# A change to a kernel

A Trainium2 kernel in raw Bass. Each change is traced through the code before it is run; then its result is given, and at the end why.

## The inputs

From the reference program:

~~~python
D_MODEL = 2048
BATCH = 1
SEQ = 256
DEPTH = 1
MIX_WIDTH = D_MODEL
ATTN_WIDTH = MIX_WIDTH // 2
SSM_WIDTH = MIX_WIDTH - ATTN_WIDTH
ATTN_HEAD_DIM = 128
ATTN_HEADS = ATTN_WIDTH // ATTN_HEAD_DIM
MOBA_BLOCK = 256
MOBA_TOPK = 3
Q_CHUNK = 32
SSM_HEAD_DIM = 64
SSM_HEADS = SSM_WIDTH // SSM_HEAD_DIM
SSM_GROUPS = 2
SSM_HEADS_PER_GROUP = SSM_HEADS // SSM_GROUPS
SSM_STATE = 128
SSM_CONV = 4
SSD_CHUNK = 128
XBC_WIDTH = SSM_WIDTH + 2 * SSM_GROUPS * SSM_STATE
IN_COLS = 3 * ATTN_WIDTH + SSM_WIDTH + XBC_WIDTH + SSM_HEADS
SPLIT_POINTS = (ATTN_WIDTH, 2 * ATTN_WIDTH, 3 * ATTN_WIDTH,
                3 * ATTN_WIDTH + SSM_WIDTH, 3 * ATTN_WIDTH + SSM_WIDTH + XBC_WIDTH)
D_FF = 5632
FFN_CONV = 3
EPS = 1e-6
ATTN_WIDTH_2 = D_MODEL // 2
HEAD_DIM_ATTN = 128
N_HEADS_ATTN = ATTN_WIDTH_2 // HEAD_DIM_ATTN
DILATION_PATTERNS = ((128, 1), (512, 4), (2048, 16))
RET_WIDTH = D_MODEL // 2
N_HEADS_RET = 4
RET_V_DIM = RET_WIDTH // N_HEADS_RET
RET_CHUNK = 128
def setup_inputs(seed=0):
    out = dict(first_inputs(seed))
    for name, value in second_inputs(seed + 1).items():
        if name != "x":
            out[name + "_2"] = value
    return out
def setup_inputs(seed=0):
    import zlib
    import numpy as np
    out = dict(_drawn_inputs(seed))
    spreads = {}
    factors = {'norm1_w': 2.876,
     'q_norm_w': 8.0,
     'k_norm_w': 8.0,
     'ssm_conv_b': 3.1,
     'ssm_norm_w': 4.646,
     'norm2_w': 4.511,
     'ffn_conv_b': 4.483,
     'norm_gain_2': 8.0,
     'b_ada_2': 4.977,
     'ret_decay_logit_f_2': 21.984,
     'final_gain_2': 23.03,
     'ret_decay_logit_b_2': 26.032}
    for name, (base, spread) in spreads.items():
        noise = np.random.default_rng([zlib.crc32(name.encode()), seed]).standard_normal(out[name].shape)
        drawn = base * np.exp(spread * noise) if base else spread * noise
        out[name] = __import__('jax').numpy.asarray(drawn.astype(out[name].dtype))
    for name, factor in factors.items():
        out[name] = (out[name] * factor).astype(out[name].dtype)
    return out
~~~

## The kernel

This version passes the check below. Parts that the changes do not touch are left out, as marked.

~~~python
from contextlib import ExitStack
import concourse.bass as bass
from concourse import mybir
F32 = mybir.dt.float32
F32R = mybir.dt.float32r
ALU = mybir.AluOpType
ACT = mybir.ActivationFunctionType
AX_X = mybir.AxisListType.X
P = 128
S = 256
D = 2048
DT = D // P
EPS = 1e-6
SCALE = float(P) ** -0.5
HEADS = 8
# ... lines 16 to 19 left out
RAW = 8
SPLIT = 4
# ... lines 22 to 24 left out
B_OUT2 = B_IN2 + 14
BLOCKS = B_OUT2 + 4
G_IN, G_OUT, G_FF = 0, 11, 15
# ... lines 28 to 37 stand in the diff
def head_tile(low, high, h):
    return low + h if h < 4 else high + h - 4
X_PARTS = ((0, 2), (2, 4), (4, 8), (8, 12), (12, 16))
COLS = dict(norm1=16, norm2=16, ssm_norm=8, q_norm=1, k_norm=1, gain2=16, final=16, b_ada=48,
            d_skip=8, ssm_conv=12 * 5, ffn_conv=88 * 4, dt_bias=1, a_log=1, decay=8, eps=1)
# ... lines 43 to 46 left out
N_PARAMS = _n
# ... lines 48 to 50 left out
def build(nc, xT, weights, w_dt, w_ada, c_rows, params, const1, const2, rows, outT):
    ctx = ExitStack()
    with ctx:
        at = [(nc.sbuf_base + 127) // 128 * 128]
        def place(name, shape, dtype=F32, offset=None):
            size = 4
            for n in shape[1:]:
                size *= n
            if offset is None:
                offset = at[0]
                at[0] += (size + 31) // 32 * 32
            t = nc.alloc_sbuf_tensor_at(name, shape, dtype, offset=offset)
            return t, offset + (size + 31) // 32 * 32
        def sem(name):
            return ctx.enter_context(nc.semaphore(name))
        X, _ = place("X", [P, DT, S])
        raw, _ = place("raw", [P, RAW, 1024])
        whi, _ = place("whi", [P, SPLIT, 1024], F32R)
        wlo, _ = place("wlo", [P, SPLIT, 1024], F32R)
        at[0] += 192
        gh, _ = place("gh", [P, DT, S], F32R)
        at[0] += 0
        gl, _ = place("gl", [P, DT, S], F32R)
        at[0] += 192
        prm, _ = place("prm", [P, N_PARAMS])
        cst, _ = place("cst", [P, 3 * P + 32])
        rb, _ = place("rb", [P, S])
        small, _ = place("small", [P, 512])
        modT, _ = place("modT", [P, 48])
        ones, ident, tri, ident32 = cst[:, 0:P], cst[:, P:2 * P], cst[:, 2 * P:3 * P], cst[:, 3 * P:]
        ada_at = at[0]
        ada_w, _ = place("ada_w", [P, 2, D])
        c_act, _ = place("c_act", [P, D])
        area = at[0]
        QKVZ, o = place("QKVZ", [P, 32, S], offset=area)
        U, o = place("U", [P, 12, S + 3], offset=o)
        mask, o = place("mask", [P, 3 * P], offset=o)
        conv_acc, _ = place("conv_acc", [P, 4, S], offset=o)
        SB1, o = place("SB1", [P, 2, 2, S], offset=o)
        PTS1, o = place("PTS1", [P, 2, 2, S], offset=o)
# ... lines 91 to 100 stand in the diff
        DTW, o = place("DTW", [P, 6, S + 8], offset=o)
        XD, o = place("XD", [P, 2, D // 2], offset=late)
        CB, o = place("CB", [P, 2, 3, P], offset=o)
        assert o <= area + 1024 * 32
        SQY = [buf[:, :, :, :].rearrange("p a b s -> p (a b) s") for buf in (PTS1, SB1)]
        YB = VS1[:, :, :, :].rearrange("p a b s -> p a (b s)")
        UG, o = place("UG", [P, 4, S + 2], offset=area)
        UV, o = place("UV", [P, 4, S + 2], offset=o)
        CG, o = place("CG", [P, 4, S], offset=o)
        CV, o = place("CV", [P, 4, S], offset=o)
        ah, o = place("ah", [P, 4, S], F32R, offset=o)
        al, o = place("al", [P, 4, S], F32R, offset=o)
# ... lines 113 to 115 left out
        TH, _ = place("TH", [P, 8, S], offset=area)
# ... lines 117 to 125 left out
        SQX4, _ = place("SQX4", [P, 2, 4, S], offset=ada_at)
        PS = ctx.enter_context(nc.psum_tensor("PS", [P, 8, 512], F32))
        def col(name, i=0, n=1):
            return prm[:, AT[name] + i:AT[name] + i + n]
# ... lines 130 to 149 left out
        s_evac = sem("s_evac")
# ... lines 151 to 160 left out
        s_nsq, s_nr, s_nrt, s_qk = sem("s_nsq"), sem("s_nr"), sem("s_nrt"), sem("s_qk")
        s_vt, s_sc, s_pt, s_pv = sem("s_vt"), sem("s_sc"), sem("s_pt"), sem("s_pv")
        s_vs, s_exp, s_pts, s_ahi, s_alo = sem("s_vs"), sem("s_exp"), sem("s_pts"), sem("s_ahi"), sem("s_alo")
        s_sb, s_nm, s_pn, s_gated = sem("s_sb"), sem("s_nm"), sem("s_pn"), sem("s_gated")
        s_ac, s_at, s_nb, s_cb, s_cbm = sem("s_ac"), sem("s_at"), sem("s_nb"), sem("s_cb"), sem("s_cbm")
        s_xt, s_xd, s_z = sem("s_xt"), sem("s_xd"), sem("s_z")
        s_r, s_e, s_ex, s_m, s_y, s_yo = sem("s_r"), sem("s_e"), sem("s_ex"), sem("s_m"), sem("s_y"), sem("s_yo")
        s_ysq, s_ysum, s_yrt, s_yn = sem("s_ysq"), sem("s_ysum"), sem("s_yrt"), sem("s_yn")
# ... lines 169 to 184 left out
        def _(sp):
# ... lines 186 to 200 left out
        def _(pool):
# ... lines 202 to 204 left out
            pool.dma_start(EM[:, :, :, :].rearrange("p h k l -> p (h k l)"),
                           rows.rearrange("h l -> (h l)").unsqueeze(0).to_broadcast([P, SSM_HEADS * 3 * P])
# ... lines 207 to 213 stand in the diff
                for b in range(2):
                    pool.wait_ge(s_ada, i * 2 + (b - 1))
# ... lines 216 to 222 left out
        def _(act):
            links = [0]
            def link(ins):
                links[0] += 1
                ins.then_inc(s_act, 1)
                act.wait_ge(s_act, links[0])
# ... lines 229 to 236 left out
            def squares(k, c, buf):
# ... lines 238 to 241 left out
                if c < 3 or k < 2:
                    act.activation(buf[:, (c > 0) * 1, :, :], X[:, 4 * c:4 * c + 4, :], ACT.Square).then_inc(s_sq, 1)
                    return
                for t in range(4):
                    act.wait_ge(s_tile, 4 * (k - 2) + t + 1)
                    act.activation(near_tile(k, t), X[:, 12 + t, :], ACT.Square).then_inc(s_sq, 1)
                    if t == 0:
                        act.activation(small[:, 241:242], col("eps"), ACT.Sqrt).then_inc(s_warm, 1)
                    if k == 3 and t < 3:
                        gained(12 + t, SQUARES[k] + 4 + t)
            def gained(t, squared):
                act.wait_ge(s_sq, squared)
                act.activation(X[:, t, :], X[:, t, :], ACT.Copy, scale=col("final", t)).then_inc(s_gain, 1)
            def root(k, n):
                act.wait_ge(s_ss, k + 1)
                act.activation(rb[:, :], PS[:, 4, 0:S], ACT.Sqrt, bias=col("eps"), scale=1.0 / n).then_inc(s_root, 1)
            def column_root(k):
                act.wait_ge(s_ss, k + 1)
                act.activation(rcol[:, k - 2, :], PS[:, 2 * late_par[k - 2], 0:2], ACT.Sqrt, bias=col("eps"),
                               scale=1.0 / D).then_inc(s_rcol, 1)
            def scaled_hi(name, first, end):
                for t in range(first, end):
                    act.activation(gh[:, t, :], X[:, t, :], ACT.Copy, scale=col(name, t)).then_inc(s_gh, 1)
# ... lines 265 to 267 left out
            act.activation(small[:, 240:241], col("eps"), ACT.Copy).then_inc(s_warm, 1)
            for u in range(DT // 2):
# ... lines 270 to 272 left out
                for t in (2 * u, 2 * u + 1):
                    act.activation(gh[:, t, :], X[:, t, :], ACT.Copy, scale=col("norm1", t)).then_inc(s_gh, 1)
# ... lines 275 to 280 left out
            def ssm_base(g, t):
                act.wait_ge(s_evac, G_IN + g + 3)
# ... lines 283 to 285 left out
                act.activation(conv_acc[:, t, :], U[:, 4 * g + t, 3:3 + S], ACT.Identity,
                               bias=col("ssm_conv", w), scale=col("ssm_conv", w + 4)).then_inc(s_base, 1)
            def ssm_silu(g):
                act.wait_ge(s_tap, 12 * (g + 1))
                act.activation(U[:, 4 * g:4 * g + 4, 3:3 + S], conv_acc[:, :, :], ACT.Silu).then_inc(s_silu, 1)
            def gate_silu(buf, at, evac, signal):
                act.wait_ge(s_evac, evac)
                act.activation(buf[:, at:at + 4, :], buf[:, at:at + 4, :], ACT.Silu).then_inc(signal, 1)
            def head_squares(h):
                if h == 0:
# ... lines 296 to 314 stand in the diff
                    act.activation(VS[:, h % 2, :, :], PS[:, 7, 0:S].rearrange("p (c d) -> p c d", c=2),
                                   ACT.Copy).then_inc(s_vs, 1)
                if step == 1:
                    act.wait_ge(s_nm, H + 1)
                    for b in range(2):
                        k = 2 * (h % 2) + b
# ... lines 321 to 327 stand in the diff
                    if layer:
                        act.activation(PTS[:, h % 2, :, :], PS[:, 5, :].rearrange("p (c d) -> p c d", c=2),
                                       ACT.Copy).then_inc(s_pts, 1)
# ... lines 331 to 349 stand in the diff
                act.activation(gh[:, 2 * k:2 * k + 2, :], buf[:, src:src + 2, :], ACT.Copy).then_inc(s_gh, 1)
            def slot1(n):
# ... lines 352 to 364 left out
                if n == 10:
                    act.wait_ge(s_sp, 1)
                    act.activation(DTW[:, 2, :], DTW[:, 1, :], ACT.Exp, scale=-1.0).then_inc(s_spe, 1)
                    act.activation(small[:, 168:169], col("a_log"), ACT.Exp).then_inc(s_spe, 1)
# ... lines 369 to 381 left out
                if n == 41:
                    gate_silu(QKVZ, Z + 4, G_IN + 5 + 2, s_z)
# ... lines 384 to 387 left out
                for g in range(2):
                    if n == 53 + g:
                        act.wait_ge(s_yo, 16)
                        act.activation(SQY[g], QKVZ[:, Z + 4 * g:Z + 4 * g + 4, :], ACT.Square).then_inc(s_ysq, 1)
                    if n == 56 + g:
# ... lines 393 to 409 stand in the diff
            for s in range(32):
                split(B_OUT, LEAD + s)
                slot1(IN_SLOTS + s)
                if s in (13, 15, 23, 31):
                    c = (13, 15, 23, 31).index(s)
                    act.wait_ge(s_evac, G_OUT + c + 3)
# ... lines 416 to 418 left out
            scaled_hi("norm2", 12, DT)
            def ffn_base(i, val):
                src, dst = (UV, CV) if val else (UG, CG)
                for t in range(4):
                    k = (i * 4 + t + (FF_TILES if val else 0)) * 4 + AT["ffn_conv"]
                    act.activation(dst[:, t, :], src[:, t, 2:2 + S], ACT.Identity, bias=prm[:, bass.ds(k, 1)],
                                   scale=prm[:, bass.ds(k + 3, 1)]).then_inc(s_fbase, 1)
# ... lines 426 to 434 left out
            act.wait_ge(s_evac, G_FF + 1 + 2)
# ... lines 436 to 438 left out
            act.wait_ge(s_evac, G_FF + 2 + 2)
            ffn_base(0, True)
            def ffn(i):
# ... lines 442 to 451 left out
                act.wait_ge(s_evac, grp + 3)
# ... lines 453 to 456 left out
                act.wait_ge(s_evac, grp + 4)
# ... lines 458 to 468 left out
            for d in range(4):
                if d < 3:
                    split(B_IN2 - 1, LEAD + 2 * d)
                    split(B_IN2 - 1, LEAD + 2 * d + 1)
                    act.wait_ge(s_evac, G_IN2 - 4 + d + 3)
                squares(2, d, SQX2)
            column_root(2)
            for t in range(DT):
                act.wait_ge(s_h, t + 1)
                act.activation(gh[:, t, :], TH[:, t % 8, :], ACT.Identity, bias=modT[:, t:t + 1]).then_inc(s_gh, 1)
# ... lines 479 to 481 left out
            def slot2(n):
# ... lines 483 to 486 left out
                if n in (36, 38, 40, 42):
# ... lines 488 to 492 left out
                    for k in range(2):
                        act.activation(E12[:, k, :, :], c2[:, 2 + k, :, :], ACT.Exp,
                                       scale=small[:, 248 + 4 * k + r:249 + 4 * k + r]).then_inc(s_de, 1)
                for r in range(RET_HEADS):
                    step = n - (RET0 + 2 * r)
# ... lines 498 to 503 left out
                    if step == 3:
# ... lines 505 to 507 left out
                        act.activation(SQR[:, r % 2, :, :], QB[:, VR2 + 2 * r:VR2 + 2 * r + 2, :], ACT.Square
                                       ).then_inc(s_rsq, 1)
                    if step == 5:
                        act.wait_ge(s_rsum, r + 1)
                        act.activation(VS2[:, r % 2, :, :], PS[:, 7, 0:S].rearrange("p (c d) -> p c d", c=2), ACT.Sqrt,
                                       bias=col("eps"), scale=1.0 / S).then_inc(s_rrt, 1)
                if 0 <= n - (IN2_SLOTS - 8) < 6:
# ... lines 515 to 522 stand in the diff
                if n % 8 == 7:
                    g = n // 8
                    act.wait_ge(s_used, 8 * B_IN2 + n + 1 + SPLIT)
                    act.activation(QB[:, 4 * g:4 * g + 4, :], acc_tiles((G_IN2 + g) % 2), ACT.Copy).then_inc(s_evac, 1)
                slot2(n)
            for s in range(32):
# ... lines 529 to 531 left out
                if s in (13, 15, 23, 31):
                    c = (13, 15, 23, 31).index(s)
                    if c < 3:
                        act.wait_ge(s_evac, G_OUT2 + c + 3)
# ... lines 536 to 543 left out
        def _(dve):
            links = [0]
            def link(ins):
                links[0] += 1
                ins.then_inc(s_dve, 1)
                dve.wait_ge(s_dve, links[0])
# ... lines 550 to 557 left out
            def finished(last, grp):
                dve.wait_ge(s_used, last + 1 + SPLIT)
                dve.wait_ge(s_evac, grp + 2)
            def add_to_x(last, grp, par, first):
                finished(last, grp)
                x = X[:, first:first + 4, :]
                dve.tensor_tensor(x, acc_tiles(par), x, ALU.add).then_inc(s_evac, 1)
# ... lines 565 to 656 left out
            def spread_x(j):
                dve.wait_ge(s_xt, j + 1)
                if j == 0:
                    dve.wait_ge(s_dts, 2)
                for c in range(2):
                    dve.tensor_tensor(XD[:, c, P * j:P * j + P].rearrange("p (h d) -> p h d", h=2),
                                      PS[:, 4 + j % 2, P * c:P * c + P].rearrange("p (h d) -> p h d", h=2),
                                      small[:, 16 + 16 * c + 2 * j:18 + 16 * c + 2 * j].unsqueeze(2).to_broadcast([P, 2, 64]),
                                      ALU.mult).then_inc(s_xd, 1)
# ... lines 666 to 685 left out
            def ssm_out(j):
# ... lines 687 to 690 left out
                dve.scalar_tensor_tensor(YB[:, j % 2, :], U[:, j, 3:3 + S], col("d_skip", j), PS[:, 6 + j % 2, 0:S],
                                         ALU.mult, ALU.add).then_inc(s_yo, 1)
                dve.wait_ge(s_yo, 2 * j + 1)
                dve.tensor_tensor(QKVZ[:, Z + j, :], YB[:, j % 2, :], QKVZ[:, Z + j, :], ALU.mult).then_inc(s_yo, 1)
            def ssm_norm(g):
                dve.wait_ge(s_yrt, g + 1)
                link(dve.reciprocal(YB[:, g, :], YB[:, g, :]))
                for t in range(4):
                    y = QKVZ[:, Z + 4 * g + t, :]
                    dve.scalar_tensor_tensor(y, y, col("ssm_norm", 4 * g + t), YB[:, g, :], ALU.mult, ALU.mult
# ... lines 701 to 710 stand in the diff
                SB = SB2 if layer else SB1
                if step == 0:
                    if layer:
                        if h >= 2:
                            dve.wait_ge(s_pt, H - 1)
# ... lines 716 to 723 stand in the diff
                    if layer:
                        dve.scalar_tensor_tensor(SB[:, h % 2, :, :], PS[:, 4, :].rearrange("p (c d) -> p c d", c=2),
# ... lines 726 to 735 left out
                if step == 1:
                    k = 2 * (h % 2)
                    dve.wait_ge(s_exp, 2 * H + 2)
                    link(dve.reciprocal(small[:, 8 + k:10 + k], small[:, 4 + k:6 + k]))
# ... lines 740 to 746 stand in the diff
                    if h >= 4:
# ... lines 748 to 761 stand in the diff
                dve.wait_ge(s_gh, before + k + 1)
                dve.tensor_tensor(gl[:, 2 * k:2 * k + 2, :], buf[:, src:src + 2, :], gh[:, 2 * k:2 * k + 2, :].bitcast(F32),
                                  ALU.subtract).then_inc(s_gl, 1)
            def slot1(n):
# ... lines 766 to 777 left out
                if 0 <= g < 3 and 1 <= j < 5:
                    ssm_taps(g, j - 1)
# ... lines 780 to 786 stand in the diff
                if 34 <= n < 34 + SSM_HEADS:
                    decay(n - 34)
# ... lines 789 to 792 left out
                if n in (54, 55):
                    dve.wait_ge(s_ysq, n - 53)
                    y = SQY[n - 54]
                    link(dve.tensor_tensor(y[:, 0:2, :], y[:, 0:2, :], y[:, 2:4, :], ALU.add))
# ... lines 797 to 811 stand in the diff
                dve.wait_ge(s_adaw[k % 2], 16 * (k // 2 + 1))
                w = ada_w[:, k % 2, :]
                dve.scalar_tensor_tensor(w, w, 1.0, c_act[:, :], ALU.mult, ALU.mult, accum_out=modT[:, k:k + 1]
                                         ).then_inc(s_ada, 1)
            for n in range(IN_SLOTS):
# ... lines 817 to 840 left out
            def ffn_evac(last, grp, par, dst):
                finished(last, grp)
                dve.tensor_tensor(dst[:, :, 2:2 + S], acc_tiles(par), rb[:, :].unsqueeze(1).to_broadcast([P, 4, S]),
                                  ALU.mult).then_inc(s_evac, 1)
# ... lines 845 to 955 left out
            for t in range(DT + 1):
                if t < DT:
                    if t >= 8:
                        dve.wait_ge(s_gl, 2 * DT + 10 + t - 7)
                    dve.scalar_tensor_tensor(TH[:, t % 8, :], X[:, t, :], modT[:, 16 + t:17 + t], spread(2),
                                             ALU.mult, ALU.mult).then_inc(s_h, 1)
                if t:
                    k = t - 1
                    dve.wait_ge(s_gh, 2 * DT + 6 + k + 1)
# ... lines 965 to 998 left out
            def slot2(n):
                if n in (36, 38, 40, 42):
                    decays((n - 36) // 2)
                for r in range(RET_HEADS):
                    step = n - (RET0 + 2 * r)
                    if step == 0:
                        decayed(r)
                    if step == 2:
                        retained(r)
                    if step == 3:
                        dve.wait_ge(s_rsq, r + 1)
                        both = SQR[:, r % 2, :, :]
                        dve.tensor_tensor(both[:, 0, :], both[:, 0, :], both[:, 1, :], ALU.add).then_inc(s_rf, 1)
                    if step == 5:
# ... lines 1013 to 1020 stand in the diff
                slot2(n)
            for s in range(32):
# ... lines 1023 to 1025 left out
                if s in (13, 15, 23, 31):
                    c = (13, 15, 23, 31).index(s)
# ... lines 1028 to 1044 left out
                    if c < 3:
                        dve.wait_ge(s_part, 4 * c + 4)
                        dve.sem_inc(s_evac, 1)
# ... lines 1048 to 1057 left out
        def _(pe):
            def product(b, out, tiles, first, last, hi, lo, apart=False, ready=None):
# ... lines 1060 to 1071 left out
                mm.then_inc(s_used, 1)
            def group(unit, j0, units, grp, par, hi, lo, need):
                pe.wait_ge(s_evac, grp + 1)
# ... lines 1075 to 1079 left out
            def last_pair(b, kts, first, unit, hi, lo):
                for t in range(4):
                    for u in range(2):
# ... lines 1083 to 1093 left out
                        if t == 3:
                            mm.then_inc(s_used, 1)
                    if t < 3:
                        mm.then_inc(s_own, 1)
            def column_squares(k, buf):
# ... lines 1099 to 1107 left out
                mm.then_inc(s_ss, 1)
                pe.wait_ge(s_icol, k - 1)
                for out in (spread(k), own[:, 0, :])[0:k - 1]:
                    for c in range(2):
                        mm = pe.matmul(out[:, P * c:P * c + P], rcol[:, k - 2, c:c + 1].to_broadcast([P, P]), ident,
                                       start=(c == 0), stop=(c == 1), skip_group_check=True)
                    mm.then_inc(s_spread, 1)
            def whole(blk, grp, par, need):
                group(blk * 8, 0, 8, grp, par, gh, gl, need)
            def stream_in(blk, grp, n, need):
                g, u = n // 8, n % 8
                if u == 0:
                    pe.wait_ge(s_evac, grp + g + 1)
# ... lines 1121 to 1123 left out
            def stream_out(blk, grp, s, base, last=False):
                g, u = OUT_UNITS[s]
                if u == 0:
                    pe.wait_ge(s_evac, grp + g + 1)
# ... lines 1128 to 1131 left out
            def sum_squares(k, buf):
# ... lines 1133 to 1135 left out
                pe.matmul(PS[:, 4, 0:S], ones, buf[:, 0, 0, :], start=True, stop=True).then_inc(s_ss, 1)
            pe.sem_inc(s_used, SPLIT)
            def attention(step, h, layer):
# ... lines 1139 to 1142 left out
                else:
                    q, k, v = (QKVZ[:, head_tile(*at_, h), :] for at_ in ((Q0, Q1), (K0, K1), (V0, V1)))
                if step == 0:
                    if layer:
                        pe.wait_ge(s_evac, (G_IN2 + 10 if h < 4 else G_IN2 + 13) + 2)
                    else:
                        pe.wait_ge(s_qk, 2 * h + 2)
                    if H >= 1:
                        pe.wait_ge(s_sb, H)
                    for c in range(2):
# ... lines 1153 to 1165 stand in the diff
                        mm = pe.transpose(PS[:, 7, P * c:P * c + P], v[:, P * c:P * c + P], ident)
                    mm.then_inc(s_vt, 1)
# ... lines 1168 to 1170 left out
                    for c in range(2):
                        for b in range(2 if layer else c + 1):
                            src = SB[:, h % 2, c, P * b:P * b + P] if layer else seen(h, c)[:, P * b:P * b + P]
# ... lines 1174 to 1180 stand in the diff
                        pe.wait_ge(s_gated, h)
                    if not layer and h:
                        pe.wait_ge(s_ahi, h)
                        if h > 4:
                            pe.wait_ge(s_gl, DT + 6 + h - 4)
                    for b in range(2):
                        first = 0 if layer else P * b
# ... lines 1188 to 1197 stand in the diff
                    pe.wait_ge(s_cst, 16)
                    sum_squares(0, SQX1)
                if n == 9:
                    pe.wait_ge(s_wdtl, 1)
                    for kt in range(DT):
# ... lines 1203 to 1205 left out
                        mm = pe.matmul(PS[:, 5, 0:S], wdt_l[:, w], gh[:, kt, :], start=False, stop=(kt == DT - 1))
                    mm.then_inc(s_dtp, 1)
                if n == 18:
                    pe.wait_ge(s_la, 1)
                    for k, src in enumerate((W1, W3)):
                        for c in range(2):
                            mm = pe.transpose(PS[:, 5, 32 * k + 16 * c:32 * k + 16 * c + 16], src[0:16, P * c:P * c + P],
                                              ident[0:16, 0:16])
                    mm.then_inc(s_dtr, 1)
                if n == 20:
                    pe.wait_ge(s_dts, 2)
                    for c in range(2):
                        pe.matmul(PS[:, 7, 16 * c:16 * c + 16], tri, LA[:, c, :], start=True, stop=True)
                    pe.matmul(PS[:, 7, 32:48], ones, LA[:, 0, :], start=True, stop=True)
# ... lines 1220 to 1233 stand in the diff
                    if g:
                        pe.wait_ge(s_nb, 1)
                        pe.wait_ge(s_at, 1)
                    bm, cm = U[:, 8 + g, 3:3 + S], U[:, 10 + g, 3:3 + S]
                    pe.matmul(PS[:, 6 + g, 0:S], bm[:, 0:P], cm, start=True, stop=True)
                    pe.matmul(PS[:, 6 + g, S:S + P], bm[:, P:S], cm[:, P:S], start=True, stop=True).then_inc(s_cb, 1)
                if 37 <= n < 37 + SSM_HEADS and n % 2:
# ... lines 1241 to 1244 left out
                    for c in range(2):
                        for q in (2 * j, 2 * j + 1):
# ... lines 1247 to 1249 left out
                            mm = pe.matmul(out, XD[:, c, 64 * q:64 * q + 64], em, start=(c == 0), stop=(c == 1),
                                           skip_group_check=True)
                    mm.then_inc(s_y, 1)
                if n in (56, 57):
# ... lines 1254 to 1273 stand in the diff
                stream_in(B_IN, G_IN, n, lambda kt: kt + 1)
                slot1(n)
            for s in range(32):
                stream_out(B_OUT, G_OUT, s, DT)
                slot1(IN_SLOTS + s)
            need_ff = lambda kt: DT + 10 + kt + 1
# ... lines 1280 to 1293 left out
            def slot2(n):
                for r in range(RET_HEADS):
                    step = n - (RET0 + 2 * r)
                    if step == 0:
                        pe.wait_ge(s_evac, G_IN2 + 8 + 2)
# ... lines 1299 to 1301 left out
                        for c in range(2):
                            for e in range(2):
                                mm = pe.transpose(PS[:, 4, S * c + P * e:S * c + P * e + P],
                                                  QB[:, VR2 + 2 * r + e, P * c:P * c + P], ident)
                        mm.then_inc(s_rvt, 1)
                        for c in range(2):
                            mm = pe.matmul(PS[:, 5, S * c:S * c + S], QB[:, KR2 + r, P * c:P * c + P], QB[:, QR2 + r, :],
                                           start=True, stop=True)
                        mm.then_inc(s_rsc, 1)
                    if step == 2:
# ... lines 1312 to 1315 left out
                        for e in range(2):
                            for c in range(2):
# ... lines 1318 to 1330 stand in the diff
                slot2(n)
            for s in range(30):
                stream_out(B_OUT2, G_OUT2, s, before + DT, last=OUT_UNITS[s][0] == 3)
# ... lines 1334 to 1339 left out
def _out_units(w):
    u = _units(w)
    return [u[g, OUT_TILES[2 * k] // 2][None] for g, k in OUT_UNITS]
def _cols(v):
    return v.reshape(-1, P).T
def kernel(**inputs):
# ... lines 1346 to 1349 left out
    f = np.float32
    w_in = a["w_in"][0]
# ... lines 1352 to 1358 stand in the diff
        if i:
            parts.append(downs[:, 2 * i - 2:2 * i])
    mix2 = _units(a["w_in_2"][0])
    parts += [mix2[g] for g in (6, 7, 12, 13, 8, 9, 10, 11, 0, 2, 4, 1, 3, 5)] + _out_units(a["w_out_2"][0])
    weights = np.concatenate([p.reshape(-1, P, 1024) for p in parts])
    assert len(weights) == BLOCKS * RAW
    w_dt = np.concatenate([w_in[:, 5632:].reshape(DT, P, 16).transpose(1, 0, 2).reshape(P, -1), np.zeros((P, 112), f)],
# ... lines 1366 to 1372 left out
    table = dict(norm1=_cols(a["norm1_w"][0]), norm2=_cols(a["norm2_w"][0]), ssm_norm=_cols(a["ssm_norm_w"][0]),
                 q_norm=_cols(a["q_norm_w"][0]), k_norm=_cols(a["k_norm_w"][0]), gain2=_cols(a["norm_gain_2"][0]),
# ... lines 1375 to 1378 left out
                 eps=np.full((P, 1), EPS, f))
# ... lines 1380 to 1404 left out
~~~

## The check

Each version is built for the chip and then run in the instruction-level simulator with its race detector on. The run must end, and the outputs must be finite and agree with the reference within bounds. A version can fail by a data race, a semaphore race, a deadlock, NaN or inf, wrong values, a read of memory that it has not written, or a refusal by the build. The simulator fills memory that was never written with NaN and refuses most reads of bytes that still belong to an earlier tile.

## Change 1, to the kernel above

~~~diff
--- before.py
+++ after.py
@@ -28,10 +28,10 @@
 G_IN2 = G_FF + 6 * FF_GROUPS
 G_OUT2 = G_IN2 + 14
 IN_SLOTS, IN2_SLOTS = 8 * 11, 8 * 14
-ATT0, ATT1, ATT2, ATT3 = 65, 87, 86, 110
-RET0 = 65
-Z, Q0, K0, V0, Q1, K1, V1 = 0, 8, 12, 16, 20, 24, 28
+NORM0, ATT0, ATT2, ATT3, RET0 = 58, 76, 84, 108, 64
+Z, Q0, K0, Q1, K1, V0, V1 = 0, 8, 12, 16, 20, 24, 28
 ZA2, ZR2, QR2, KR2, VR2, Q02, K02, V02, Q12, K12, V12 = 0, 8, 16, 20, 24, 32, 36, 40, 44, 48, 52
+CONVERTED = (80, 81, 82, 83, 87, 90)
 OUT_TILES = [8, 9, 10, 11, 12, 13, 14, 15, 0, 1, 2, 3, 4, 5, 6, 7]
 OUT_UNITS = ([(0, k) for k in range(6)] + [(1, k) for k in range(6)] + [(0, 6), (0, 7), (1, 6), (1, 7)]
              + [(2, k) for k in range(8)] + [(3, k) for k in range(8)])
@@ -91,10 +91,12 @@
         VS1, o = place("VS1", [P, 2, 2, P], offset=o)
         assert o <= nc.sbuf_usable_end, (o, nc.sbuf_usable_end)
         EM, e = place("EM", [P, SSM_HEADS, 3, P], offset=ada_at)
+        HSQ, o1 = place("HSQ", [P, 2, 2, S], offset=ada_at)
+        HRT, _ = place("HRT", [P, 2, 2, S], offset=o1)
         assert e <= area
         ACUM, _ = place("ACUM", [SSM_HEADS, 3, P], offset=area + 1024 * Q0)
         SQX1, _ = place("SQX1", [P, 2, 4, S], offset=area + 1024 * Q0)
-        late = area + 1024 * V0
+        late = area + 1024 * Q1
         wdt_f, o = place("wdt_f", [P, DT * 16 + 112], offset=late)
         wdt_h, o = place("wdt_h", [P, DT * 16 + 112], F32R, offset=o)
         wdt_l, o = place("wdt_l", [P, DT * 16 + 112], F32R, offset=o)
@@ -207,7 +209,7 @@
                            ).then_inc(s_r, 16)
             pool.wait_ge(s_yo, 2 * 8)
             pool.dma_start(c_act[:, :], c_rows).then_inc(s_crow, 16)
-            pool.wait_ge(s_evac, G_OUT + 2)
+            pool.wait_ge(s_qk, 2 * HEADS)
             for b in range(2):
                 pool.dma_start(ada_w[:, b, :], w_ada[b, :, :]).then_inc(s_adaw[b], 16)
             with pool.Fori(1, ADA_TILES // 2) as i:
@@ -296,19 +298,19 @@
                     act.wait_ge(s_ysum, 2)
                 if h >= 2:
                     act.wait_ge(s_nr, h - 1)
-                act.wait_ge(s_evac, (G_IN + 7 if h < 4 else G_IN + 10) + 2)
+                act.wait_ge(s_evac, (G_IN + 7 if h < 4 else G_IN + 9) + 2)
                 q = head_tile(Q0, Q1, h)
-                act.activation(PTS1[:, h % 2, :, :], QKVZ[:, q:q + 5:4, :], ACT.Square).then_inc(s_nsq, 1)
+                act.activation(HSQ[:, h % 2, :, :], QKVZ[:, q:q + 5:4, :], ACT.Square).then_inc(s_nsq, 1)
             def head_root(h):
                 act.wait_ge(s_nr, h + 1)
                 if h >= 2:
                     act.wait_ge(s_qk, 2 * h - 2)
-                act.activation(SB1[:, h % 2, :, :], PS[:, 6 + h % 2, :].rearrange("p (c d) -> p c d", c=2), ACT.Sqrt,
-                               bias=col("eps"), scale=1.0 / P).then_inc(s_nrt, 1)
+                act.activation(HRT[:, h % 2, :, :], PS[:, 6:8, S:2 * S], ACT.Sqrt, bias=col("eps"), scale=1.0 / P
+                               ).then_inc(s_nrt, 1)
             def attention(step, h, layer):
                 H = layer * HEADS + h
                 SB, PTS, VS = (SB2, PTS2, VS2) if layer else (SB1, PTS1, VS1)
-                if step == 3:
+                if step == 4:
                     act.wait_ge(s_vt, H + 1)
                     if H >= 2:
                         act.wait_ge(s_pv, H - 1)
@@ -321,7 +323,7 @@
                         rows = SB[:, h % 2, b, :] if layer else seen(h, b)
                         act.activation(rows, rows, ACT.Exp, bias=small[:, k:k + 1],
                                        accum_out=small[:, 4 + k:5 + k]).then_inc(s_exp, 1)
-                if step == 3:
+                if step == 4:
                     act.wait_ge(s_pt, H + 1)
                     if H >= 2:
                         act.wait_ge(s_pv, H - 1)
@@ -331,19 +333,19 @@
                     else:
                         act.activation(PTS[:, h % 2, :, :].rearrange("p c d -> p (c d)")[:, 0:3 * P], PS[:, 5, 0:3 * P],
                                        ACT.Copy).then_inc(s_pts, 1)
-                if step == 5 and layer == 0:
+                if step == 6 and layer == 0:
                     act.wait_ge(s_pv, H + 1)
                     if h < 4:
                         act.activation(QKVZ[:, Q0 + h, :], PS[:, 6, 0:S], ACT.Copy).then_inc(s_ahi, 1)
                     else:
                         act.activation(gh[:, 8 + h, :], PS[:, 6, 0:S], ACT.Copy).then_inc(s_ahi, 1)
-                if step == 5 and layer == 1 and h >= 4:
+                if step == 6 and layer == 1 and h >= 4:
                     act.wait_ge(s_gated, h + 1)
                     act.activation(gh[:, 8 + h, :], QB[:, ZA2 + h, :], ACT.Copy).then_inc(s_ahi, 1)
-            def attention_slot(n, b, h0, layer):
-                for h in range(h0, h0 + 4):
+            def attention_slot(n, b, h0, heads, layer):
+                for h in range(h0, h0 + heads):
                     step = n - (b + 2 * (h - h0))
-                    if 0 <= step < 6:
+                    if 0 <= step < 7:
                         attention(step, h, layer)
             def converted(k, buf, a, b):
                 src = a + 2 * k if k < 4 else b + 2 * (k - 4)
@@ -393,17 +395,19 @@
                         act.wait_ge(s_ysum, g + 1)
                         act.activation(YB[:, g, :], PS[:, 6 + g, 0:S], ACT.Sqrt, bias=col("eps"), scale=1.0 / 512
                                        ).then_inc(s_yrt, 1)
-                for b, h0 in ((58, 0), (80, 4)):
-                    h, odd = divmod(n - b, 2)
-                    if not odd and 0 <= h < 4:
-                        head_squares(h0 + h)
-                    if not odd and 1 <= h < 5:
-                        head_root(h0 + h - 1)
-                if 0 <= n - (IN_SLOTS - 8) < 6:
+                h, off = divmod(n - NORM0, 4)
+                if off == 0 and 0 <= h < HEADS:
+                    head_root(h)
+                h, off = divmod(n + 2 - NORM0, 4)
+                if off == 0 and 0 <= h < HEADS:
+                    head_squares(h)
+                if n in CONVERTED:
                     act.wait_ge(s_yn, 8)
-                    converted(n - (IN_SLOTS - 8), QKVZ, Z, Q0)
-                attention_slot(n, ATT0, 0, 0)
-                attention_slot(n, ATT1, 4, 0)
+                    k = CONVERTED.index(n)
+                    if k >= 4:
+                        act.wait_ge(s_ahi, 2 * k - 6)
+                    converted(k, QKVZ, Z, Q0)
+                attention_slot(n, ATT0, 0, 8, 0)
             for n in range(IN_SLOTS):
                 split(B_IN, LEAD + n)
                 slot1(n)
@@ -515,8 +519,8 @@
                     act.wait_ge(s_ry, 2 * RET_HEADS)
                     act.wait_ge(s_gated, 4)
                     converted(n - (IN2_SLOTS - 8), QB, ZR2, ZA2)
-                attention_slot(n, ATT2, 0, 1)
-                attention_slot(n, ATT3, 4, 1)
+                attention_slot(n, ATT2, 0, 4, 1)
+                attention_slot(n, ATT3, 4, 4, 1)
             for n in range(IN2_SLOTS):
                 if n >= len(TURNS) - 2:
                     split(B_IN2, LEAD + n)
@@ -701,10 +705,10 @@
                                              ).then_inc(s_yn, 1)
             def head_norm(h):
                 dve.wait_ge(s_nrt, h + 1)
-                link(dve.reciprocal(SB1[:, h % 2, :, :], SB1[:, h % 2, :, :]))
+                link(dve.reciprocal(HRT[:, h % 2, :, :], HRT[:, h % 2, :, :]))
                 for k in range(2):
                     t = QKVZ[:, head_tile(Q0, Q1, h) + 4 * k, :]
-                    dve.scalar_tensor_tensor(t, t, col("k_norm" if k else "q_norm"), SB1[:, h % 2, k, :],
+                    dve.scalar_tensor_tensor(t, t, col("k_norm" if k else "q_norm"), HRT[:, h % 2, k, :],
                                              ALU.mult, ALU.mult).then_inc(s_qk, 1)
             def attention(step, h, layer):
                 H = layer * HEADS + h
@@ -716,8 +720,6 @@
                         link(dve.scalar_tensor_tensor(SB[:, h % 2, :, :], c2[:, 0, :, :], -2.0 ** -(h + 1),
                                                       c2[:, 1, :, :], ALU.mult, ALU.add))
                     dve.wait_ge(s_sc, H + 1)
-                    if not layer and h % 4 < 2:
-                        dve.wait_ge(s_qk, 2 * h + 6)
                     if H >= 2:
                         dve.wait_ge(s_pt, H - 1)
                     k = 2 * (h % 2)
@@ -740,7 +742,7 @@
                     for b in range(2):
                         rows = SB[:, h % 2, b, :] if layer else seen(h, b)
                         dve.tensor_scalar(rows, rows, small[:, 8 + k + b:9 + k + b], None, ALU.mult).then_inc(s_pn, 1)
-                if step == 5 and layer:
+                if step == 6 and layer:
                     dve.wait_ge(s_pv, H + 1)
                     z = QB[:, ZA2 + h, :]
                     dve.tensor_tensor(z, PS[:, 6, 0:S], z, ALU.mult).then_inc(s_gated, 1)
@@ -748,14 +750,14 @@
                         dve.wait_ge(s_gated, h + 1)
                         dve.wait_ge(s_ahi, H - 3)
                         dve.tensor_tensor(gl[:, 8 + h, :], z, gh[:, 8 + h, :].bitcast(F32), ALU.subtract).then_inc(s_gl, 1)
-                if step == 5 and not layer and h >= 4:
+                if step == 6 and not layer and h >= 4:
                     dve.wait_ge(s_ahi, h + 1)
                     dve.tensor_tensor(gl[:, 8 + h, :], PS[:, 6, 0:S], gh[:, 8 + h, :].bitcast(F32),
                                       ALU.subtract).then_inc(s_gl, 1)
-            def attention_slot(n, b, h0, layer):
-                for h in range(h0, h0 + 4):
+            def attention_slot(n, b, h0, heads, layer):
+                for h in range(h0, h0 + heads):
                     step = n - (b + 2 * (h - h0))
-                    if 0 <= step < 6:
+                    if 0 <= step < 7:
                         attention(step, h, layer)
             def converted(k, before, buf, a, b):
                 src = a + 2 * k if k < 4 else b + 2 * (k - 4)
@@ -780,7 +782,8 @@
                 dt_steps(n)
                 if n == 21:
                     bias_steps()
-                if 24 <= n < 32:
+                if 24 <= n < 32 and n % 2:
+                    spread_x(n - 25)
                     spread_x(n - 24)
                 if n in (32, 33):
                     masked(n - 32)
@@ -797,15 +800,12 @@
                     dve.tensor_tensor(y[:, 0, :], y[:, 0, :], y[:, 1, :], ALU.add).then_inc(s_yf, 1)
                 if n in (57, 58):
                     ssm_norm(n - 57)
-                if n in (60, 62, 64, 66):
-                    head_norm((n - 60) // 2)
-                if n in (82, 84, 86, 88):
-                    head_norm((n - 82) // 2 + 4)
-                if 0 <= n - (IN_SLOTS - 8) < 6:
-                    dve.wait_ge(s_ahi, 4)
-                    converted(n - (IN_SLOTS - 8), DT, QKVZ, Z, Q0)
-                attention_slot(n, ATT0, 0, 0)
-                attention_slot(n, ATT1, 4, 0)
+                h, off = divmod(n - 1 - NORM0, 4)
+                if off == 0 and 0 <= h < HEADS:
+                    head_norm(h)
+                if n in CONVERTED:
+                    converted(CONVERTED.index(n), DT, QKVZ, Z, Q0)
+                attention_slot(n, ATT0, 0, 8, 0)
             def ada_first(k):
                 if k == 0:
                     dve.wait_ge(s_c, 1)
@@ -1013,8 +1013,8 @@
                         gated(r)
                 if 0 <= n - (IN2_SLOTS - 8) < 6:
                     converted(n - (IN2_SLOTS - 8), 3 * DT + 6, QB, ZR2, ZA2)
-                attention_slot(n, ATT2, 0, 1)
-                attention_slot(n, ATT3, 4, 1)
+                attention_slot(n, ATT2, 0, 4, 1)
+                attention_slot(n, ATT3, 4, 4, 1)
             for n in range(IN2_SLOTS):
                 if n >= len(TURNS) - 2:
                     split(B_IN2, LEAD + n)
@@ -1153,13 +1153,12 @@
                         at, keys = (S * c, S) if layer else (P * c, P + P * c)
                         mm = pe.matmul(PS[:, 4, at:at + keys], q[:, P * c:P * c + P], k[:, 0:keys], start=True, stop=True)
                     mm.then_inc(s_sc, 1)
-                if step == 3:
+                if step == 4:
                     if layer:
                         pe.wait_ge(s_evac, (G_IN2 + 11 if h < 4 else G_OUT2) + 2)
                         pe.wait_ge(s_rrt, RET_HEADS)
                     else:
-                        pe.wait_ge(s_evac, (G_IN + 8 if h < 4 else G_OUT) + 2)
-                        pe.wait_ge(s_nrt, 4 if h < 4 else 8)
+                        pe.wait_ge(s_evac, (G_IN + 10 if h < 4 else G_OUT) + 2)
                     if H >= 1:
                         pe.wait_ge(s_vs, H)
                     for c in range(2):
@@ -1174,7 +1173,7 @@
                             at = S * b + (P * c if layer or not b else 0)
                             mm = pe.transpose(PS[:, 5, at:at + P], src, ident)
                     mm.then_inc(s_pt, 1)
-                if step == 5:
+                if step == 6:
                     pe.wait_ge(s_pts, H + 1)
                     pe.wait_ge(s_vs, H + 1)
                     if layer and h:
@@ -1188,10 +1187,10 @@
                         mm = pe.matmul(PS[:, 6, first:S], VS[:, h % 2, b, :], PTS[:, h % 2, b, 0:S - first],
                                        start=(b == 0), stop=(b == 1))
                     mm.then_inc(s_pv, 1)
-            def attention_slot(n, b, h0, layer):
-                for h in range(h0, h0 + 4):
+            def attention_slot(n, b, h0, heads, layer):
+                for h in range(h0, h0 + heads):
                     step = n - (b + 2 * (h - h0))
-                    if 0 <= step < 6:
+                    if 0 <= step < 7:
                         attention(step, h, layer)
             def slot1(n):
                 if n == 6:
@@ -1220,14 +1219,14 @@
                     for c in range(2):
                         mm = pe.matmul(PS[0:16, 7, S + P * c:S + P * c + P], LA[:, c, :], tri, start=True, stop=True)
                     mm.then_inc(s_ac, 1)
-                if 24 <= n < 32:
-                    j = n - 24
+                if 24 <= n < 32 and n % 2:
                     pe.wait_ge(s_silu, 2)
-                    if j >= 2:
-                        pe.wait_ge(s_xd, 2 * j - 2)
-                    for c in range(2):
-                        mm = pe.transpose(PS[:, 4 + j % 2, P * c:P * c + P], U[:, j, 3 + P * c:3 + P * c + P], ident)
-                    mm.then_inc(s_xt, 1)
+                    for j in (n - 25, n - 24):
+                        if j >= 2:
+                            pe.wait_ge(s_xd, 2 * j - 2)
+                        for c in range(2):
+                            mm = pe.transpose(PS[:, 4 + j % 2, P * c:P * c + P], U[:, j, 3 + P * c:3 + P * c + P], ident)
+                        mm.then_inc(s_xt, 1)
                 if n in (32, 33):
                     g = n - 32
                     pe.wait_ge(s_silu, 3)
@@ -1254,20 +1253,15 @@
                     g = n - 56
                     pe.wait_ge(s_yf, g + 1)
                     pe.matmul(PS[:, 6 + g, 0:S], ones, SQY[g][:, 0, :], start=True, stop=True).then_inc(s_ysum, 1)
-                for b, h0 in ((60, 0), (82, 4)):
-                    h, odd = divmod(n - b, 2)
-                    if not odd and 0 <= h < 4:
-                        h += h0
-                        pe.wait_ge(s_nsq, h + 1)
-                        if h < 2:
-                            pe.wait_ge(s_yrt, 2)
-                        if h == 4:
-                            pe.wait_ge(s_ahi, 4)
-                        if h >= 2:
-                            pe.wait_ge(s_nrt, h - 1)
-                        pe.matmul(PS[:, 6 + h % 2, :], ones, PTS1[:, h % 2, :, :], start=True, stop=True).then_inc(s_nr, 1)
-                attention_slot(n, ATT0, 0, 0)
-                attention_slot(n, ATT1, 4, 0)
+                h, off = divmod(n - NORM0, 4)
+                if off == 0 and 0 <= h < HEADS:
+                    pe.wait_ge(s_nsq, h + 1)
+                    if h:
+                        pe.wait_ge(s_nrt, h)
+                    for k in range(2):
+                        mm = pe.matmul(PS[:, 6 + k, S:2 * S], ones, HSQ[:, h % 2, k, :], start=True, stop=True)
+                    mm.then_inc(s_nr, 1)
+                attention_slot(n, ATT0, 0, 8, 0)
             W1, W3 = DTW[:, 1, :], DTW[:, 3, :]
             LA = small[:, 88:120].rearrange("p (c h) -> p c h", c=2)
             for n in range(IN_SLOTS):
@@ -1318,13 +1312,13 @@
                                 mm = pe.matmul(PS[:, 6, S * e:S * e + S], PTS2[:, r % 2, c, P * e:P * e + P],
                                                SB2[:, r % 2, c, :], start=(c == 0), stop=(c == 1))
                         mm.then_inc(s_ro, 1)
-                    if step == 5:
+                    if step == 4:
                         pe.wait_ge(s_rf, r + 1)
                         if r:
                             pe.wait_ge(s_rrt, r)
                         pe.matmul(PS[:, 7, 0:S], ones, SQR[:, r % 2, 0, :], start=True, stop=True).then_inc(s_rsum, 1)
-                attention_slot(n, ATT2, 0, 1)
-                attention_slot(n, ATT3, 4, 1)
+                attention_slot(n, ATT2, 0, 4, 1)
+                attention_slot(n, ATT3, 4, 4, 1)
             before = 2 * DT + 10
             for n in range(IN2_SLOTS):
                 stream_in(B_IN2, G_IN2, n, lambda kt: before + kt + 1)
@@ -1352,7 +1346,7 @@
     gates = _units(a["w_up"][0])
     downs = _units(a["w_down"][0])
     xbc, qkvz = _units(w_in[:, 4096:5632]), _units(w_in[:, :4096])
-    parts = [xbc] + [qkvz[g] for g in (6, 7, 0, 2, 4, 1, 3, 5)] + _out_units(a["w_out"][0])
+    parts = [xbc] + [qkvz[g] for g in (6, 7, 0, 2, 1, 3, 4, 5)] + _out_units(a["w_out"][0])
     for i in range(FF_GROUPS + 1):
         if i < FF_GROUPS:
             parts += [gates[i], gates[FF_GROUPS + i]]
~~~

### Trace

1. Hunks in order.
- Constants: NORM0=58, ATT0=76 for eight heads, ATT2/ATT3/RET0 earlier; QKVZ order becomes Z,Q0,K0,Q1,K1,V0,V1; CONVERTED is a list of slots.
- Placement: HSQ and HRT lie at `ada_at`; `late` moves to Q1.
- Pool: the ada_w loads wait `s_qk` 16.
- ACT: squares go to HSQ; the root reads `PS[:, 6:8, S:2 * S]` into HRT; attention steps 3/5 become 4/6; `attention_slot` takes a head count; norms are spaced by 4; `converted` gets `s_ahi` waits. Layer 2 calls are reshaped.
- DVE: head_norm uses HRT; the `s_qk` wait at attention step 0 and the `s_ahi` 4 wait are gone; spread_x runs in pairs.
- PE: attention steps 4/6; the `s_nrt` wait before the V transposes is gone; transposes are paired; the norm matmuls go to banks 6 and 7, upper halves, without `s_yrt` or `s_ahi`; the retention sum moves to step 4.
- Host: QKVZ weight blocks are reordered.

2. Do weights, tiles and evacuation counts agree? The new groups 3..10 are Z0,Z1,Q0,K0,Q1,K1,V0,V1, matching tiles 0,4,8,...,28 if the unshown evacuation still places groups in sequence. `ssm_base` waits `G_IN + g + 3` for group g, so a finished group g means s_evac = g+3. Q1/K1 need group 8: 11 = `G_IN + 9 + 2`. V0 is group 9: 12 = `G_IN + 10 + 2`. V1 is group 10: 13 = `G_OUT + 2`. All match.

3. Does `late` move? V0 was 16 and Q1 is now 16, so the address is identical. The wdt, DTW, XD and CB bytes meet the same group evacuations as before.

4. HSQ and HRT take 4096 bytes each, both inside the first ada_w buffer (8192) and over EM's start. The last EM reads are PE's y matmuls, n up to 52. ACT's first HSQ write, n=56, waits `s_ysum` 2, which PE raises at n=57 after them. Pool's ada_w DMA waits `s_qk` 16, the last HRT use on DVE; HSQ's last PE read precedes that through s_nr and s_nrt. The memory is safe, and the 8192 bytes fit.

5. Can ACT at n=56 hang on s_ysum 2? PE at 57 needs s_yf 2, from DVE n=55, which needs s_ysq 2, from ACT n=54. PE runs on units split some slots ahead by LEAD (value left out). With a positive lead no cycle appears.

6. Norm rhythm: squares at 56+4h, root and matmul at 58+4h, norm at 59+4h. h=0: 56/58/59; h=4: 72/74/75; h=7: 84/86/87. Attention step 0 is at 76+2h: 76, 84 and 90. Each is later than its norm, and PE waits `s_qk` 2h+2. HSQ reuse has `s_nr` h-1; HRT reuse has `s_qk` 2h-2. These buffers rotate correctly.

7. CONVERTED: k=0..3 at 80..83 and k=4 at 87 with s_ahi 2 (h=1 copied at 84), k=5 at 90 with s_ahi 4 (h=3 at 88). DVE subtracts k=5 at n=90 before head 4's gl write in the same slot, so the s_gl order k0..k5,h4 holds. The split waits guarding gh against unit 80 are left out; k=0 stays at slot 80.

8. Paired transposes: at n=25, j=0,1; at n=27, j=2 waits s_xd 2 and j=3 waits 4; at n=31, j=6 waits 10 and j=7 waits 12. DVE issues j in the same order, and banks 4 and 5 alternate. This closes on `pe.wait_ge(s_xd, 2 * j - 2)`.

9. Now banks 6 and 7. The norm matmuls write columns 256:512 of both, while pv uses `PS[:, 6, 0:S]` and the V transposes `PS[:, 7, ...]`. The bytes are disjoint, but are the accesses to one bank ordered? The Trainium skill's PSUM page says any two of TensorE, ScalarE and VectorE on one bank and quadrant at once collide, disjoint columns included, and calls for guarding by bank.

10. Run n=82. The offset is 24, so h=6: PE waits s_nsq 7 and s_nrt 6, writes both upper halves, raises s_nr to 7. ACT root(6) waits `s_nr` 7 and starts reading `PS[:, 6:8, S:2 * S]`. PE goes on to `attention_slot`: head 0 is at step 6 and waits s_pts 1 and s_vs 1, both from ACT n=80. The `s_ahi` wait needs h nonzero, so it is skipped. PE writes `PS[:, 6, 0:S]`. Nothing waits s_nrt 7. The read of bank 6 by ACT and the write by PE are unordered, and both become ready at about the same moment.

11. The same slot has head 1 at step 4: the transpose into bank 7 waits s_evac 12 and s_vs 1, not s_nrt 7. The removed `pe.wait_ge(s_nrt, 4 if h < 4 else 8)` was the wait on root reads. n=86 repeats it with root(7), head 2's pv and head 3's transpose; there s_ahi 2 and s_vs 3 come from earlier ACT slots, before root(7).

12. An earlier place is n=58. PE's h=0 norm matmul writes bank 7 after s_nsq 1. ACT raised that at n=56, before its n=57 square root of `PS[:, 6 + g, 0:S]` with g=1. The `s_yrt` 2 wait was removed, so this ACT read of bank 7 and the PE write are unordered too. Timing may separate them, but no printed wait does.

13. The V transpose of head 0 at n=80 against root(5) at 78 depends on the DVE evacuation at n=79, whose lines are left out; this one stays open.

14. Retention sum at step 4: it waits s_rf r+1 from DVE step 3, and bank 7 reuse waits s_rrt r. Layer 2 V transposes keep `s_rrt`. These hold.

15. Weighing: layout, counts, buffer reuse and liveness hold in the printed lines. The fault is in banks 6 and 7, shared by halves between norm and other work after the bank-covering waits were dropped; the first unordered pair is at n=58, the tightest at n=82. The values would be right if only bytes counted, which is the remaining route to a pass. Forecast: a PSUM bank conflict between PE and ACT.

Verdict before the run: it fails with a data race (chance of passing: 32 in 100).

### Result

The version failed with a data race.

~~~text
PsumBankConflict: PSUM bank conflict (core 0): PE WRITE(PS) and the earlier Activation READ(PS) both use PSUM bank 7, partitions 0-31, and nothing orders them: the earlier instruction is Activation instruction #124 and engine PE is only synchronized with Activation instructions through #122.
Prior Instruction I-547 : ACT Activation wait:S[s_ysum]>=2 out=[dt.float32@VS1_68_set+256:[[512, 128], [1, 256]]] in=[dt.float32@PS_set+3584:[[4096, 128], [1, 256]], dt.float32@prm_55_set+552:[[553, 128], [1, 1]], 0.001953125, 0] func=ActivationFunctionType.Sqrt  update:S[s_yrt]++1
Current Instruction I-5851 :  PE Matmult out=[dt.float32@PS_set+3840:[[4096, 128], [1, 256]]] in=[dt.float32@HSQ_70_set+256:[[1024, 128], [1, 256]], dt.float32@cst_56_set:[[416, 128], [1, 128]]] start_tensor_calc=True stop_tensor_calc=True tile_size=(128, 128) tile_position=(0, 0)  update:S[s_nr]++1
~~~

## Trying a fix

Step 12 found it: Activation #124 is the Sqrt I-547 reading bank 7, Matmult I-5851 is the first norm write, and the dropped s_yrt wait orders them. Steps 10 and 11 name the later root conflicts; unguarded s_vs and s_ahi copies before h=6 and 7 are the same slip.

~~~diff
--- before.py
+++ after.py
@@ -1259,7 +1259,15 @@
                     if h:
                         pe.wait_ge(s_nrt, h)
+                    else:
+                        pe.wait_ge(s_yrt, 2)
+                    if h >= 6:
+                        pe.wait_ge(s_vs, 2 * h - 11)
+                    if h == 7:
+                        pe.wait_ge(s_ahi, 2)
                     for k in range(2):
                         mm = pe.matmul(PS[:, 6 + k, S:2 * S], ones, HSQ[:, h % 2, k, :], start=True, stop=True)
                     mm.then_inc(s_nr, 1)
+                    if h >= 5:
+                        pe.wait_ge(s_nrt, h + 1)
                 attention_slot(n, ATT0, 0, 8, 0)
             W1, W3 = DTW[:, 1, :], DTW[:, 3, :]
~~~

PE now waits for the last readers of banks 6 and 7 before each norm, and for the root reads of norms 5, 6 and 7 before attention touches those banks. The s_vs counts are 1 and 3, s_ahi is 2. The new risk is the same-slot wait on ACT: a deadlock if its split ran ahead of PE's current unit, which is unlikely. Left-out lines could still hide another conflict. Chance of passing: 80 in 100.

The patched version passed the check.

The run confirms that the patched version passes the check; it was not run on a chip. The patch cures the fault and keeps the shared halves. Its waits at h=6 and 7 stand directly before head 0's and head 2's bank 6 products. The one at h=5 stands earlier than the rule needs: bank 7 is next written at n=80, so the wait could also stand just before that V transpose. No run tested the waits singly.

## Why change 1 failed

The rule is in the message and on the Trainium skill's PSUM page: different engines must not touch one bank and quadrant together, even in disjoint columns. Before the change, `if h < 2:` with `pe.wait_ge(s_yrt, 2)` protected the first norm products; for h=0 the rotating root wait is skipped. A chip would be exposed to PSUM_COLLISION and bad reads if the two overlap; not run.

The trace in hindsight. Step 12 decided it and names the exact pair; steps 10 and 11 found real sibling gaps at n=82 and n=86. One bound is loose: step 4 says "n up to 52", while the last n that `37 <= n < 37 + SSM_HEADS and n % 2` admits is 51; the conclusion is unaffected.

Step 10's "about the same moment" is a guess at timing, and its "Nothing waits s_nrt 7" is too broad: PE waits for it at n=86 for h=7, too late for the n=82 accesses. The trace missed the reverse direction: the norm matmul at n=82 against ACT's `VS` copy of head 0 from n=80, because `s_nsq` 7 is raised before that copy. At n=86 the same holds for head 2's copy from n=84 and for head 1's `s_ahi` copy out of bank 6, also in ACT's slot n=84.

The patched version has waits for all of these. Its `s_nrt` 6 wait at n=78 also removes step 13's doubt there; for the failing version step 13 stays open. Steps 2, 5, 7 and 13 leaned on left-out lines.

To carry over. When a change moves a PSUM result into the free half of a shared bank and drops waits, check every other engine's access to that whole bank, on the 32-partition quadrants that both touch, in both directions, including the first trip, where the rotating wait is skipped.
